# A change to a kernel

A Trainium2 kernel in Tile. Each change is traced through the code before it is run; then its result is given, and at the end why.

## The inputs

From the reference program:

~~~python
D_MODEL = 2048
BATCH = 1
SEQ = 256
DEPTH = 1
HEAD_DIM = 128
N_HEADS = D_MODEL // HEAD_DIM
N_KV_HEADS = 4
ROPE_DIM = HEAD_DIM // 4
ROPE_THETA = 500000.0
N_IDX_HEADS = 16
IDX_DIM = 64
IDX_ROPE_DIM = IDX_DIM // 4
TOPK_MAX = 256
Q_BLOCK = 128
D_RNN = (4 * D_MODEL // 3) // 256 * 256
LRU_BLOCKS = 16
LRU_BLOCK = D_RNN // LRU_BLOCKS
CONV_WIDTH = 4
LRU_C = 8.0
D_FF = (8 * D_MODEL // 3 + 255) // 256 * 256
LN_EPS = 1e-5
DN_ALPHA = (2.0 * DEPTH) ** 0.25
DN_BETA = (8.0 * DEPTH) ** -0.25
IN_WIDTHS = (N_HEADS * HEAD_DIM, N_KV_HEADS * HEAD_DIM, N_KV_HEADS * HEAD_DIM,
             N_IDX_HEADS * IDX_DIM, IDX_DIM, N_IDX_HEADS, D_RNN, D_RNN, 2 * D_MODEL)
IN_TOTAL = sum(IN_WIDTHS)
kernel_name = "hybrid_dsa_rglru_macaron_deepnorm"
_drawn_inputs = setup_inputs
def setup_inputs(seed: int = 0) -> dict:
    key = jax.random.key(seed)
    ks = jax.random.split(key, 24)
    f32 = jnp.float32
    L = DEPTH
    def nrm(k, shape, fan_in, mult=1.0):
        return jax.random.normal(k, shape, f32) * (fan_in ** -0.5) * mult
    def gain(k):
        return 1.0 + 0.02 * jax.random.normal(k, (L, D_MODEL), f32)
    def bias(k, n):
        return 0.02 * jax.random.normal(k, (L, n), f32)
    u = jax.random.uniform(ks[13], (L, D_RNN), f32, minval=0.9, maxval=0.999)
    s = u ** (1.0 / LRU_C)
    lru_lambda = jnp.log(s) - jnp.log1p(-s)
    return {
        "x": jax.random.normal(ks[0], (BATCH, SEQ, D_MODEL), f32),
        "positions": jnp.tile(jnp.arange(SEQ, dtype=jnp.int32)[None, :], (BATCH, 1)),
        "ffn1_w_in": nrm(ks[1], (L, D_MODEL, 2 * D_FF), D_MODEL),
        "ffn1_w_out": nrm(ks[2], (L, D_FF, D_MODEL), D_FF, DN_BETA),
        "ln1_g": gain(ks[3]),
        "ln1_b": bias(ks[4], D_MODEL),
        "w_in": nrm(ks[5], (L, D_MODEL, IN_TOTAL), D_MODEL),
        "conv_w": nrm(ks[6], (L, CONV_WIDTH, D_RNN), CONV_WIDTH),
        "conv_b": bias(ks[7], D_RNN),
        "lru_wa": nrm(ks[8], (L, LRU_BLOCKS, LRU_BLOCK, LRU_BLOCK), LRU_BLOCK),
        "lru_ba": bias(ks[9], D_RNN),
        "lru_wx": nrm(ks[10], (L, LRU_BLOCKS, LRU_BLOCK, LRU_BLOCK), LRU_BLOCK),
        "lru_bx": bias(ks[11], D_RNN),
        "lru_lambda": lru_lambda,
        "w_attn_branch": nrm(ks[12], (L, N_HEADS * HEAD_DIM, D_MODEL), N_HEADS * HEAD_DIM),
        "w_rnn_branch": nrm(ks[14], (L, D_RNN, D_MODEL), D_RNN),
        "w_out": nrm(ks[15], (L, D_MODEL, D_MODEL), D_MODEL, DN_BETA),
        "ln2_g": gain(ks[16]),
        "ln2_b": bias(ks[17], D_MODEL),
        "ffn2_w_in": nrm(ks[18], (L, D_MODEL, 2 * D_FF), D_MODEL),
        "ffn2_w_out": nrm(ks[19], (L, D_FF, D_MODEL), D_FF, DN_BETA),
        "ln3_g": gain(ks[20]),
        "ln3_b": bias(ks[21], D_MODEL),
    }
def setup_inputs(seed=0):
    import zlib
    import numpy as np
    out = dict(_drawn_inputs(seed))
    spreads = {}
    factors = {'ln1_g': 2.724,
     'conv_b': 4.052,
     'lru_ba': 45.345,
     'lru_bx': 34.224,
     'ln2_g': 2.877,
     'ln2_b': 2.797,
     'ln3_g': 8.268,
     'ln3_b': 7.957}
    for name, (base, spread) in spreads.items():
        noise = np.random.default_rng([zlib.crc32(name.encode()), seed]).standard_normal(out[name].shape)
        drawn = base * np.exp(spread * noise) if base else spread * noise
        out[name] = __import__('jax').numpy.asarray(drawn.astype(out[name].dtype))
    for name, factor in factors.items():
        out[name] = (out[name] * factor).astype(out[name].dtype)
    return out
~~~

## The kernel

This version passes the check below. Parts that the changes do not touch are left out, as marked.

~~~python
from collections import deque
from contextlib import ExitStack
import concourse.bass as bass
import concourse.tile as tile
from concourse import mybir
from concourse._compat import with_exitstack
F32 = mybir.dt.float32
F32R = mybir.dt.float32r
I32 = mybir.dt.int32
AF = mybir.ActivationFunctionType
OP = mybir.AluOpType
AX = mybir.AxisListType.X
P = 128
S = 256
D = 2048
FF = 5632
NK = D // P
NKF = FF // P
NB = 4
NBK = NKF // NB
# ... lines 21 to 26 left out
ALPHA = 2.0 ** 0.25
# ... lines 28 to 40 left out
for _k, _w in (("ln1_g", NK), ("ln1_b", NK), ("ln2_g", NK), ("ln2_b", NK), ("ln3_g", 4), ("ln3_b", 4), ("conv_w", 4 * NR),
               ("conv_b", NR), ("ba", NR), ("bx", NR), ("lam", NR)):
    COLS[_k] = (_n, _w)
# ... lines 44 to 49 stand in the diff
K0_BUFS = 4
K1_BUFS = 3
# ... lines 52 to 57 left out
QUARTERS = {"P1": 0, "Q5": 1, "P6": 3, "P2": 2}
ORDER = (0, 1, 3, 2)
BEFORE = {"Q5": ("P1", 0, 1), "P6": ("Q5", 0, 3), "Q4": ("P2", 0, 2)}
# ... lines 61 to 88 stand in the diff
    forms = [(f, q) for q in chunks for f in FORMS]
    lead = len(plain) - len(forms) if lead is None else lead
    plan, plain = plain[:lead], plain[lead:]
    for f in forms:
        plan += [f] + plain[:1]
        plain = plain[1:]
    return plan
MIXED = {"wG": {nb: mixed_plan(NK, (0,)) for nb in WGA},
         "wab": {nb: mixed_plan(NH, (0,), 2) for nb in WAB},
# ... lines 98 to 106 stand in the diff
LAG_LN = 3
WARM = 10
WARM_END = 13
PIECE = 1024
class Weights:
    def __init__(self, nc, pool, pieces, on_piece):
        self.nc, self.pool, self.on_piece = nc, pool, on_piece
# ... lines 114 to 119 stand in the diff
        self.done = set()
        self.hl = {}
        self.loaded = 0
        self.split = 0
        self.cur = -1
        self.limit = None
        self.step = PIECE
# ... lines 127 to 133 stand in the diff
    def load_to(self, i):
        nc = self.nc
# ... lines 136 to 147 stand in the diff
                    self.quarter[form[1], j] = t
            elif k not in self.raw:
                n = ap.shape[1]
                if form in QUADS.values():
                    t = [self.small(f"rq{self.loaded}_{j}") for j in range(4)]
                elif n == S:
                    t = self.pool.tile([P, 3 * P], F32, name=f"raw{self.loaded}", tag="at", bufs=2)
                else:
                    t = self.pool.tile([P, PIECE], F32, name=f"raw{self.loaded}", tag="raw", bufs=RAW_BUFS)
# ... lines 157 to 164 left out
                self.raw[k] = t
            self.loaded += 1
    def ahead(self, n=AHEAD):
        i = self.cur
        while n and i + 1 < len(self.pieces):
# ... lines 170 to 172 left out
    def add(self, q, i, j):
        v = self.quarter[q, i]
        self.nc.vector.tensor_tensor(v, v, self.quarter[q, j], op=OP.add)
# ... lines 176 to 182 stand in the diff
                    if (before, q) not in self.done:
                        return
                    self.done.remove((before, q))
                    self.add(q, a, b)
                    if f == "Q4":
# ... lines 188 to 193 stand in the diff
            t = self.quarter[q, 0]
        elif form == "Q3":
            t = self.quarter[q, 3]
        elif form == "P2":
            t = self.quarter[q, 2]
        else:
            t = self.quarter.pop((q, 1 if form == "P7" else 0))
        return t
    def small(self, name):
        return self.pool.tile([P, 512], F32, name=name, tag="u", bufs=U_BUFS)
    def quads(self, k, form):
        v = self.nc.vector
        b = self.raw[k]
        if form == QUADS["p1q3"]:
            t = self.sums[k] = [self.small(f"wq{self.split}_{j}") for j in range(2)]
# ... lines 209 to 220 left out
    def split_to(self, i, step=None):
        nc = self.nc
        step = step or self.step
        while self.split <= min(i, len(self.pieces) - 1):
            form = self.pieces[self.split][1]
            self.load_to(self.split)
            k = self.key(self.split)
            n = self.size(self.split)
            if n == S:
                h, l = (self.pool.tile([P, S], F32R, name=f"{c}{self.split}", tag="t", bufs=T_BUFS) for c in ("wh", "wl"))
            else:
                h = self.pool.tile([P, PIECE], F32R, name=f"wh{self.split}", tag="wh", bufs=HL_BUFS)
                l = self.pool.tile([P, PIECE], F32R, name=f"wl{self.split}", tag="wl", bufs=HL_BUFS)
            if form in QUADS.values():
                parts = [(b, *(x[:, f * 512:(f + 1) * 512] for x in (h, l)))
                         for f, b in enumerate(self.quads(k, form))]
            elif form:
                src = self.wide(self.split, *form)
                parts = [(src, h, l)]
            else:
                parts = [tuple(x[:, q:min(n, q + step)] for x in (self.raw[k], h, l)) for q in range(0, n, step)]
            for src, hp, lp in parts:
# ... lines 243 to 249 stand in the diff
                    self.quarter.pop((q, 3))
                self.done.add(form)
            elif form in LASTS:
                del self.raw[k]
            self.split += 1
    def unit(self, n):
        if self.cur < 0 or self.off == self.size(self.cur):
            self.hl.pop(self.cur, None)
# ... lines 258 to 262 left out
            self.on_piece()
# ... lines 264 to 268 left out
class Background:
    def __init__(self):
        self.lanes = {}
    def add(self, lane, gen, width=1):
        self.lanes.setdefault(lane, [deque(), [], width])[0].append(gen)
    def step(self):
        for lane in list(self.lanes):
            queue, active, width = self.lanes[lane]
            for g in list(active):
                if next(g, StopIteration) is StopIteration:
                    active.remove(g)
            if len(active) < width and queue:
                g = queue.popleft()
                if next(g, StopIteration) is not StopIteration:
                    active.append(g)
    def busy(self, lane):
        return lane in self.lanes and bool(self.lanes[lane][0] or self.lanes[lane][1])
    def drain(self, *lanes):
        while any(self.busy(l) for l in lanes):
            self.step()
class Lazy:
    def __init__(self, n, per, make, ahead=1):
        self.n, self.per, self.make, self.ahead = n, per, make, ahead
        self.tiles = []
        self.made = 0
        self.halves = None
    def __len__(self):
        return self.n
    def __getitem__(self, k):
        while self.made < min(self.n // self.per, k // self.per + 1 + self.ahead):
            self.tiles += self.make(self.made)
            self.made += 1
        return self.tiles[k]
@with_exitstack
def tile_layer(ctx, tc, x_fm, x_tm, pos, f1a, f1o, wA, wki, wB, wG, lru, lru_x, wab, wrb, wo, f2a, f2o,
# ... lines 304 to 309 stand in the diff
    count = [0]
    def name(s):
        count[0] += 1
        return f"{s}{count[0]}"
    def U(s="u", dt=F32):
        return pool.tile([P, 512], dt, name=name(s), tag="u", bufs=U_BUFS)
    def UHL(s):
        return U(s, F32R).rearrange("p (a t) -> p a t", a=2)
    def T1(s="t"):
        return pool.tile([P, S], F32, name=name(s), tag="t", bufs=T_BUFS)
    def SM(n, s="s", dt=F32):
        return pool.tile([P, 32], dt, name=name(s), tag="sm", bufs=19)[:, :n]
    def C(shape, s, dt=F32):
        return pool.tile(shape, dt, name=s)
    def CB():
        return psum.tile([P, 512], F32, name=name("mm"), tag="mm", bufs=2)
    def OB():
        return psum.tile([P, 512], F32, name=name("ob"), tag="ob", bufs=2)
# ... lines 328 to 333 left out
        return [CB(), CB()] if turn[0] else [OB(), OB()]
    def BP():
# ... lines 336 to 348 stand in the diff
                s, nb, i = next(fills)
                k = NB * s + i
# ... lines 351 to 357 stand in the diff
        ap = {}
        for f, k in plan:
            if f == "c":
                pieces.append((w[:, k * 512:k * 512 + PIECE], None))
            else:
                if k not in ap:
                    ap[k] = w[:, k * 2048:(k + 1) * 2048]
                pieces.append((ap[k], QUADS[f]))
    def blocks(key, w, order):
        for nb in order:
            if nb in MIXED[key]:
                mixed(w[nb], MIXED[key][nb])
            else:
                plain([w[nb]])
    a_order = (6, 7, None, 4, 5, 0, 1, 2, 3)
    ffn_pieces(f1a, f1o, 1)
    for b in a_order:
        plain([wki if b is None else wA[b]])
# ... lines 376 to 378 left out
    for i in range(NR + LAG):
        if i < NR:
            plain([wB[RX + i], wB[RG + i]])
        if i == NR:
            plain([wG[4]])
        if i >= LAG:
            g, c = divmod(i - LAG, TPG)
            plain([lru[g][:, c * 2 * P:(c + 1) * 2 * P]])
    plain(wG[4 + nb] for nb in range(1, 4))
# ... lines 388 to 394 stand in the diff
    tri = C([P, P], "tri")
    G.memset(tri, 0.0)
# ... lines 397 to 400 left out
    def split_x(k2):
        r = []
        for c in range(2):
            src = xraw[k2][:, c * S:(c + 1) * S]
            hl = UHL("xs")
            A.activation(hl[:, 0], src, AF.Copy)
            V.tensor_tensor(hl[:, 1], src, hl[:, 0], op=OP.subtract)
            r.append(hl)
# ... lines 409 to 414 left out
    for _ in range(WARM):
        T.matmul(warm[:, :P], tri, tri, start=True, stop=True)
    cols = C([P, NCOLS], "cols")
# ... lines 418 to 421 left out
    G.iota(jp, pattern=[[1, P]], base=0, channel_multiplier=-1)
# ... lines 423 to 438 left out
        V.tensor_scalar(ident, jp, 0.0, None, op0=OP.is_equal)
# ... lines 440 to 446 left out
        V.tensor_tensor(tmp, tri, ident, op=OP.mult)
        V.tensor_reduce(own, tmp, axis=AX, op=OP.add)
        V.tensor_scalar(tri, tri, own, NEG, op0=OP.is_gt, op1=OP.mult)
# ... lines 450 to 485 left out
        V.tensor_tensor(ya, lam, n, op=OP.max)
        V.tensor_scalar(ya, ya, 86.0, None, op0=OP.min)
        V.tensor_scalar(n, ya, 1.4426950408889634, 12582912.0, op0=OP.mult, op1=OP.add)
        V.tensor_scalar(n, n, 12582912.0, None, op0=OP.subtract)
        yield
        r = SM(NR)
        V.scalar_tensor_tensor(r, n, 0.693359375, ya, op0=OP.mult, op1=OP.subtract)
# ... lines 493 to 503 left out
        V.tensor_tensor(e, e, bi.bitcast(F32), op=OP.mult)
        z = SM(NR)
        z2 = SM(NR)
        V.tensor_scalar(z, e, 2.0, None, op0=OP.add)
        V.reciprocal(z, z)
        V.tensor_tensor(z, z, e, op=OP.mult)
        V.tensor_tensor(z2, z, z, op=OP.mult)
# ... lines 511 to 516 left out
        V.tensor_tensor(q, q, z, op=OP.mult)
        V.scalar_tensor_tensor(q, q, 2.0, y, op0=OP.mult, op1=OP.add)
        V.tensor_scalar(sp2, q, LRU_C / 4, None, op0=OP.mult)
        V.tensor_scalar(sp4, q, -LRU_C / 2, None, op0=OP.mult)
    xs = Lazy(NK, 2, split_x, 0)
# ... lines 522 to 532 left out
    xs.ahead = 2
# ... lines 534 to 539 left out
    def left(src, forms, k, new=None):
# ... lines 541 to 549 left out
        V.tensor_tensor(l, s, h, op=OP.subtract)
        forms[k] = h, l
    def left_x(forms):
        for _ in range(7):
# ... lines 554 to 560 left out
    xf = {}
    bg.add("main", later(first_consts(), W.last.ins))
    bg.add("main", later(left_x(xf), W.last.ins))
    Y = [[None] * 4 for _ in range(2)]
    def load_x():
        for _ in range(9):
            yield
        for nb in range(4):
            for t in range(2):
                Y[t][nb] = U("y")
                nc.sync.dma_start(Y[t][nb], x_tm[t * P:(t + 1) * P, nb * 512:(nb + 1) * 512])
            ready.add(nb)
            yield
    bg.add("y", load_x())
    def row(v, nb, s):
        t = U(s)
# ... lines 577 to 583 stand in the diff
        for nb in range(4):
            gr, br = row(g, nb, "gr"), row(b, nb, "br")
            yield
            for t in range(2):
                y = Y[t][nb]
# ... lines 589 to 597 stand in the diff
        return v.rearrange("p (b c h) -> p b c h", h=2, c=4)
    def mmB(ps, x, w, first, last):
        T.matmul(ps, w[0], turns(x.rearrange("p a t -> p (a t)")), start=first, stop=False)
        T.matmul(ps[:, :S], w[1], turns(x[:, 0]), start=False, stop=last)
    def blockB(x):
        ps = MM()
        for k in range(len(x)):
            mmB(ps, x[k], W.unit(P), k == 0, k == len(x) - 1)
        return ps
    def three(ps, xh, xl, w, start, stop, seeded=False):
        h, l = (v.rearrange("p (a h c) -> p a c h", h=2, c=P) for v in w)
        T.matmul(ps, xh, h, start=start, stop=False, skip_group_check=seeded)
        T.matmul(ps, xh, l, start=False, stop=False, skip_group_check=seeded)
        T.matmul(ps, xl, h, start=False, stop=stop, skip_group_check=seeded)
    def tokens(ps, x, t, w, start, stop, seeded=False):
# ... lines 613 to 615 left out
        ln, x.halves = x.halves, None
        W.step = 512
        base = W.cur + 1
        W.limit = base + AHEAD
# ... lines 620 to 626 left out
        W.step = PIECE
# ... lines 628 to 631 left out
        W.limit = None
    def blockF(x, forms, plan, bank):
        c = e = None
        seen = set()
        last = {f: i for i, (f, k) in enumerate(plan)}
        top = max(last["c"], last.get("p2", 0)), max(last["c"], last.get("q4p6", 0))
        first = next(k for f, k in plan if f == "c")
        for i, (form, k) in enumerate(plan):
# ... lines 640 to 674 left out
    def sop(forms, q, i):
        return lambda r: tuple(v[:, i * P:(i + 1) * P] for v in forms[2 * q + r])
# ... lines 677 to 684 stand in the diff
        def banks(t):
            if not c[t]:
                c[t] = [(CB, OB)[t]() for _ in range(2)]
            return c[t]
        def first(k, end):
            ws = [W.unit(512) for _ in range(2)]
            for t in range(2):
                for j in range(2):
                    tokens(banks(t)[j], x[k], t, ws[j], k == 0, k == NK - 1)
            for t in range(2 if end else 0):
                s = U("z")
                urgent(A.activation, s, c[t][0], AF.Silu)
                urgent(V.tensor_tensor, s, s, c[t][1], op=OP.mult)
                done(0, t, s)
        def plain(n, k, end):
# ... lines 700 to 716 stand in the diff
                     "Q4": ("E", xop(x, k, 1, 1)), "Q5": ("D", sop(forms, k, 0)), "P6": ("A", sop(forms, k, 1)),
                     "P7": ("A", sop(forms, k, 2))}[form]
            ps = bank[n]
# ... lines 720 to 722 left out
            for r in range(2):
                three(ps[b], *op(r), W.unit(512), new and r == 0, end and r == 1, form not in ("P1", "Q5"))
            if not end:
                return
            if form == "P1":
                ps["A"] = CB()
                urgent(A.activation, ps["A"], ps["B"], AF.Copy, scale=-1.0)
            elif form == "Q5":
                z[n]["d"] = U("zd")
                urgent(A.activation, z[n]["d"], ps["D"], AF.Copy)
            elif form == "P6":
                z[n]["u"] = U("zu")
                urgent(A.activation, z[n]["u"], ps["A"], AF.Copy)
            elif form == "P7":
                ps["E"] = CB()
                urgent(A.activation, ps["E"], ps["A"], AF.Copy, scale=-1.0)
        skip = 0
# ... lines 740 to 746 stand in the diff
            if form == "o":
                fill()
            elif n == 0:
                first(k, end)
            elif form == "c":
# ... lines 752 to 757 stand in the diff
        p1, p6, p7, q5 = e[0][:, :S], e[0][:, S:], e[1][:, :S], e[1][:, S:]
        z, w, f = U("zm"), U("wm"), U("fm")
# ... lines 760 to 768 left out
        V.tensor_tensor(w, w, f, op=OP.add)
        return [[v[:, t * S:(t + 1) * S] for v in (z, w)] for t in range(2)]
    def column_block(x, forms, plan):
        if plan:
            return blockM(x, forms, plan)
# ... lines 774 to 777 left out
    def form_task(x, forms, k, new):
        f = U("f")
        for c in range(2):
            hl = x[2 * k + c]
            V.tensor_tensor(f[:, c * S:(c + 1) * S], hl[:, 0], hl[:, 1], op=OP.add)
        left(f, forms, k, new)
        yield
    def make_forms(x, new):
        forms = {}
# ... lines 787 to 789 left out
    def blockA(x, ps=None, finish=None, lag=0, ln=None, banks=None):
        seeded = ps is not None
        ps = ps or banks or pair()
# ... lines 793 to 803 left out
        for k0, k1 in ranges:
# ... lines 805 to 817 left out
    def sumB(ps, s=None):
# ... lines 819 to 826 left out
        return V.tensor_tensor(turns(dst), ordered(src), turns(sub), op=OP.subtract)
    def split(dst, f):
        A.activation(dst[:, 0], f, AF.Copy)
        V.tensor_tensor(dst[:, 1], f, dst[:, 0], op=OP.subtract)
    stats = {}
    def new_stats():
        stats["st"] = [pool.tile([P, 24], F32, name=name("st"), tag="st", bufs=2) for _ in range(2)]
    class Norm:
        last = False
        eps = 4.0 * EPS
        def chain(self, t):
# ... lines 838 to 841 left out
            V.tensor_scalar(ve, mv[:, 1:2], self.eps, None, op0=OP.add)
            G.tensor_tensor(r, ve, mhalf, op=OP.pow)
# ... lines 844 to 850 stand in the diff
            self.hs.halves = self
        def half(self, t):
            with tc.high_priority():
                self.emit(t)
        def emit(self, t):
            if t == 0:
                self.first = [UHL("hs") for _ in range(8)]
                self.f = [[U("f") for _ in range(2)] if self.forms is not None and nb in FAST else None
                          for nb in range(2)]
            for nb in range(2):
                self.norm(nb, t)
                ps = BP()
                for j in range(4):
                    T.transpose(ps[:, j * P:(j + 1) * P], Y[t][nb][:, j * P:(j + 1) * P], ident)
# ... lines 865 to 892 left out
        def block(self, nb):
# ... lines 894 to 896 left out
            hs = []
            for c2 in range(2):
                ps = BP()
                for c in range(2):
                    for t in range(2):
                        T.transpose(ps[:, c * S + t * P:c * S + (t + 1) * P],
                                    Y[t][nb][:, (2 * c2 + c) * P:(2 * c2 + c + 1) * P], ident)
                fast = self.forms is not None and nb in FAST
                fs = U("f") if fast else None
                for c in range(2):
                    hl = UHL("hs")
                    f = fs[:, c * S:(c + 1) * S] if fast else T1()
                    self.out(nb * 4 + c2 * 2 + c, hl, f, ps[:, c * S:(c + 1) * S])
                    hs.append(hl)
# ... lines 911 to 917 stand in the diff
        def __init__(self, g, b):
            self.g, self.b = g, b
        def product(self, x, sums):
            rows = [(row(self.g, nb, "gr"), row(self.b, nb, "br")) for nb in range(3)]
            ps = sums()
            with tc.manual_schedule():
                n = len(x)
                ws = []
                for k in range(n):
                    ws.append(W.unit(512))
# ... lines 928 to 931 left out
                self.turned(0)
                warm = BP()
                for _ in range(WARM_END):
# ... lines 935 to 955 left out
        def turned(self, t):
            ps = BP()
            for j in range(4):
                T.transpose(ps[:, j * P:(j + 1) * P], Y[t][3][:, j * P:(j + 1) * P], ident)
            o = U("o")
            for j in range(4):
                d, c = o[:, j * P:(j + 1) * P], ps[:, j * P:(j + 1) * P]
                A.activation(d, c, AF.Identity, scale=col("ln3_g", j), bias=col("ln3_b", j))
            nc.sync.dma_start(out[t, 3], o)
# ... lines 965 to 974 left out
    def columns(x, forms):
        n = len(x)
        turn[0] = 0
        for nb in range(3):
            banks = pair()
            if nb == 2:
                last = opened(pair())
            plan = MIXED["wo"].get(nb)
            if plan:
                ps = blockM(x, forms, plan, banks)
            else:
                for k in range(n):
                    w = W.unit(512)
# ... lines 988 to 991 left out
        return last
    def out_product(x, ln, ps):
        def end(t):
            with tc.high_priority():
                V.bn_stats(stats["st"][t][:, 18:24], ps[t])
                ln.chain(t)
# ... lines 998 to 1004 stand in the diff
                yield
            ps = BP()
            for k in range(NB):
                T.transpose(ps[:, k * P:(k + 1) * P], z[:, k * P:(k + 1) * P], ident)
            h, l = U("gh", F32R), U("gl", F32R)
            urgent(A.activation, h, ps, AF.Copy)
            urgent(V.tensor_tensor, l, ps, h, op=OP.subtract)
            g[n][t] = h, l
        def G(n, k):
            return lambda t: tuple(v[:, k * P:(k + 1) * P] for v in g[n][t])
        fills = deque(FILLS)
        open_ps = []
        def seed():
            s, nb, _ = fills[0]
            open_ps[:] = OB(), OB()
            assert nb in ready
            for t in range(2):
                A.activation(open_ps[t], Y[t][nb], AF.Copy, scale=2.0 if s else 2.0 * scale)
        def fill():
            if not open_ps:
                seed()
            s, nb, k0 = fills.popleft()
            for k in (k0, k0 + 1):
                w = W.unit(512)
                for t in range(2):
                    tokens(open_ps[t], G(s, k), t, w, False, k == NB - 1, True)
            if k0 + 2 == NB:
                for t in range(2):
                    A.activation(Y[t][nb], open_ps[t], AF.Copy, scale=0.5)
# ... lines 1034 to 1040 stand in the diff
        before = [G(NBK - 2, k) for k in range(NB)]
        def add(ps, x, first, stop):
            for k, v in enumerate(x):
                w = W.unit(512)
                for t in range(2):
                    tokens(ps[t], v, t, w, first and k == 0, stop and k == NB - 1)
        def sums():
            ps2 = [OB(), OB()]
            add(ps2, before, True, False)
            bg.drain("gate")
# ... lines 1051 to 1056 left out
            last = opened([CB(), CB()])
            add(ps2, final, False, True)
            summed(2, [[p] for p in ps2])
            return last
        if ln.last:
            ln.product(before + final, sums)
# ... lines 1063 to 1070 stand in the diff
    mpool = mixer.enter_context(tc.tile_pool(name="mx", bufs=1))
    def QG(s, dt=F32):
        return mpool.tile([P, 512], dt, name=name(s), tag="qg", bufs=6)
    def GA(s, dt=F32):
        return mpool.tile([P, 512], dt, name=name(s), tag="ga", bufs=8)
    qT, kT, v, qiT = [None] * 8, [None] * 2, [None] * 2, [None] * 4
    kiT = C([P, S], "kiT")
    wi = C([P, 2, NIH], "wi")
    bias, score = (pool.tile([P, 3 * P], F32, name=n, tag="at", bufs=2) for n in ("bias", "score"))
# ... lines 1080 to 1088 left out
        V.tensor_tensor(a, t1, cb, op=OP.mult)
        V.tensor_tensor(b, t2, sb, op=OP.mult)
        V.tensor_tensor(d, t2, cb, op=OP.mult)
        V.tensor_tensor(e, t1, sb, op=OP.mult)
        V.tensor_tensor(t1, a, b, op=OP.subtract)
        V.tensor_tensor(t2, d, e, op=OP.add)
# ... lines 1095 to 1125 left out
        ps = BP()
# ... lines 1127 to 1137 left out
        ps = BP()
# ... lines 1139 to 1179 left out
        V.tensor_scalar(bt, sc, TAKEN, NEG, op0=OP.not_equal, op1=OP.mult)
# ... lines 1181 to 1183 left out
    done = set()
    pair_T, parts = {}, {}
    def head(h):
# ... lines 1187 to 1191 left out
        ps = BP()
# ... lines 1193 to 1210 left out
        ps = BP()
# ... lines 1212 to 1224 left out
        V.tensor_tensor(queries(pl), src, queries(ph), op=OP.subtract)
# ... lines 1226 to 1230 left out
        ps = BP()
# ... lines 1232 to 1257 left out
        ps = blockA(hs)
# ... lines 1259 to 1272 left out
    ga, forms = [], None
    for nb in range(4):
        if WGA and nb == WGA[0]:
            forms = make_forms(hs, QG)
        ps = column_block(hs, forms, MIXED["wG"].get(nb))
# ... lines 1278 to 1281 left out
    bg.drain("rope", "qk", "head")
    forms = make_forms(ya, QG) if WAB else None
    for nb in range(4):
        ps = column_block(ya, forms, MIXED["wab"].get(nb))
# ... lines 1286 to 1325 left out
        for gate in range(2):
# ... lines 1327 to 1333 left out
        for gate in range(2):
# ... lines 1335 to 1337 left out
        for gate in range(2):
            T.matmul(ps[:, gate * S:(gate + 1) * S], w[:, (2 + gate) * P:(3 + gate) * P], x, start=not gate, stop=False)
    def strips(ps, tiles, w):
        for gate in range(2):
# ... lines 1342 to 1345 left out
    def lru_gates(i, ps):
# ... lines 1347 to 1354 left out
        last = A.activation(vw[:, :S], r, AF.Tanh, scale=sp2[:, i:i + 1], bias=sp2[:, i:i + 1])
# ... lines 1356 to 1358 left out
    def gates(nb, banks=None):
        ps = blockA(hs, banks=banks)
# ... lines 1361 to 1363 left out
    xgs, xcs, tiles, lxs, pairs = {}, {}, [], [], []
    for j in range(NR + LAG):
# ... lines 1366 to 1391 left out
        if j >= LAG:
# ... lines 1393 to 1399 left out
            if c == TPG - 1:
# ... lines 1401 to 1404 left out
                last = lru_gates(k, ps)
# ... lines 1406 to 1408 left out
    for nb in range(1, 4):
        gates(nb)
    hs = None
    bg.drain("rec")
    mg = [None] * NK
    def merged(nb):
        for _ in range(4):
            yield
        for c2 in range(2):
# ... lines 1418 to 1422 left out
            for c in range(2):
                hl = (GA if c2 == 0 else QG if nb < 3 else U)("mg", F32R).rearrange("p (a t) -> p a t", a=2)
                split(hl, ps[:, c * S:(c + 1) * S])
                mg[4 * nb + 2 * c2 + c] = hl
            yield
    forms, mforms = make_forms(yr, U) if WRB else None, None
    for nb in range(4):
        if WO and nb == 3:
            mforms = make_forms(mg, U)
        ps = column_block(yr, forms, MIXED["wrb"].get(nb))
        for t in range(2):
            d = gr[nb][t]
            for o, p in matched(d, ps[t]):
                V.scalar_tensor_tensor(o, o, 1.0, p, op0=OP.add, op1=OP.mult)
# ... lines 1437 to 1458 stand in the diff
        return w
    def f_out(w):
        return c(w.reshape(NKF, P, 4, 2, P, 2).transpose(2, 1, 0, 3, 5, 4)).reshape(4, P, NKF * 512)
    def a_blocks(w):
        nk, n = w.shape[0] // P, w.shape[1] // 512
        return c(w.reshape(nk, P, n, 2, P, 2).transpose(2, 1, 0, 3, 5, 4)).reshape(n, P, nk * 512)
# ... lines 1465 to 1468 left out
    def quartered(key, w):
        for nb, plan in MIXED[key].items():
            for q in {k for f, k in plan if f in FORMS}:
                v = w[nb, :, q * 2048:(q + 1) * 2048]
                v[:] = c(v.reshape(P, 2, 4, 256).transpose(0, 2, 1, 3)).reshape(P, 2048)
        return w
# ... lines 1475 to 1477 left out
    xs = slots(x[0])
# ... lines 1479 to 1486 left out
    for g in range(GRP):
# ... lines 1488 to 1490 left out
        for m in (wa, wx):
# ... lines 1492 to 1494 left out
            d.append(diag.reshape(P, P))
        lr.append(np.stack(u, 1).reshape(P, -1))
        lx.append(np.concatenate([m[g, n, :P, P:] for m in (wa, wx) for n in range(4)] + d, axis=1))
    def pc(vec, n):
        return vec.reshape(n, P).T
    cols = np.concatenate([pc(ln1_g[0], NK), pc(ln1_b[0], NK), pc(ln2_g[0], NK), pc(ln2_b[0], NK), pc(ln3_g[0, 1536:], 4), pc(ln3_b[0, 1536:], 4)]
                          + [pc(regrouped(conv_w[0, k]), NR) for k in range(4)]
                          + [pc(regrouped(a[0]), NR) for a in (conv_b, lru_ba, lru_bx, lru_lambda)], axis=1)
# ... lines 1503 to 1513 stand in the diff
    import numpy as np
    import concourse.bacc as bacc
    from concourse.bass_utils import run_bass_kernel_spmd
    arrays = _layout(**{k: np.asarray(v) for k, v in inputs.items()})
    nc = bacc.Bacc("TRN2", target_bir_lowering=False, num_devices=1)
    args = [nc.dram_tensor(k, a.shape, mybir.dt.from_np(a.dtype), kind="ExternalInput").ap()
            for k, a in arrays.items()]
    args.append(nc.dram_tensor("out", (2, 4, P, 512), F32, kind="ExternalOutput").ap())
# ... lines 1522 to 1527 left out
    return y.reshape(S // 8, 2, 4, D).transpose(0, 2, 1, 3).reshape(1, S, D)
~~~

## The check

Each version is built for the chip and then run in the instruction-level simulator with its race detector on. The run must end, and the outputs must be finite and agree with the reference within bounds. A version can fail by a data race, a semaphore race, a deadlock, NaN or inf, wrong values, a read of memory that it has not written, or a refusal by the build. The simulator fills memory that was never written with NaN and refuses most reads of bytes that still belong to an earlier tile. Tile gives a tile its slot at its first write; tiles of one tag take their slots in the order in which the code first writes them, while other ready work may be reordered; a deadlock over slots is found when the kernel is built.

## Change 1, to the kernel above

~~~diff
--- before.py
+++ after.py
@@ -44,6 +44,7 @@
     _n += _w
 NCOLS = _n
 LAG = 2
+PRE_STEPS = 2
 U_BUFS = 49
 T_BUFS = 8
 RAW_BUFS = 6
@@ -61,28 +62,39 @@
 SUMS = 2
 PIECE = 1024
 FAST = (1, 2, 3)
+MADE = {1: (1,), **{n: (0, 3) for n in range(2, 8)}}
 WGA, WAB, WRB, WO = (), (0, 1, 2, 3,), (0, 1, 2, 3,), (0, 1, 2,)
 STEADY = ("o H P6 o Q3 P6 Q3 o P6 o Q3 P2 o P7 o P7 "
           "P7 P2 P2 c Q4 o Q4 h c Q4 h o h c h h c")
 EARLY = ("c c c c c c c c c c c c c c c c",
-         "P1 P1 Q5 Q5 P6 Q3 P6 Q3 o o P2 P7 o P7 o P2 c o c o c Q4 c Q4 c h c h c h c h h c")
+         "P1 P1 Q5 Q5 P6 Q3 P6 Q3 o o P2 P7 o P7 o P2 c o c o c Q4 c Q4 c h c h c h c h h c h h")
+FOUR = ("o H P6 o P6 Q3 P6 P6 o Q3 o P7 Q3 P7 o P7 Q3 P7 P2 o P2 Q4 h P2 o Q4 h h P2 o Q4 h h Q4 h h")
 LAST = "o H o P6 Q3 P6 Q3 o o P6 Q3 P2 P7 P7 P7 P2 P2 c Q4 Q4 c Q4 c c o o"
-def wide_plan():
+def chunks(layer, n):
+    if n == 0:
+        return ()
+    if n == 1:
+        return FAST[:2]
+    return (1, 0, 2, 3) if layer == 2 and len(MADE.get(n, ())) == 2 else FAST
+def wide_plan(layer):
     def fast(n):
-        return FAST[:2] if n == 1 else FAST
+        return chunks(layer, n) if n < NBK else ()
     def group(n, *items):
         return [(n, f, fast(n)[i]) for f, i in items if i < len(fast(n))]
     def head(n):
-        return group(n, ("P1", 0), ("Q5", 0), ("P1", 1), ("Q5", 1), ("P1", 2), ("Q5", 2)) if n < NBK else []
+        return group(n, *((f, i) for i in range(4) for f in ("P1", "Q5")))
+    def steps(n):
+        return LAST if n == NBK - 1 else EARLY[n] if n < 2 else FOUR if len(fast(n)) == 4 else STEADY
     plan = []
     for n in range(NBK):
         fill = [(n, "o", 0)]
-        h = head(n + 1)
-        plain = [(n, "c", k) for k in range(NK) if n == 0 or k // 4 not in fast(n)]
+        h = head(n + 1)[:-1]
+        plain = [(n, "c", k) for k in range(NK) if k // 4 not in fast(n)]
         left = {}
-        for f in (LAST if n == NBK - 1 else EARLY[n] if n < 2 else STEADY).split():
+        for f in steps(n).split():
             i = left[f] = left.get(f, -1) + 1
-            plan += fill if f == "o" else plain[i:i + 1] if f == "c" else h[i:i + 1] if f == "h" else head(n)[5:] if f == "H" else group(n, (f, i))
+            plan += (fill if f == "o" else plain[i:i + 1] if f == "c" else h[i:i + 1] if f == "h"
+                     else head(n)[-1:] if f == "H" else group(n, (f, i)))
     return plan
 def mixed_plan(n, chunks, lead=None):
     plain = [("c", k) for q in range(n // 4) if q not in chunks for k in (4 * q, 4 * q + 2)]
@@ -98,9 +110,13 @@
          "wrb": {nb: mixed_plan(NR, (0,)) for nb in WRB},
          "wo": {nb: mixed_plan(NK, (0,)) for nb in WO}}
 FILLS = [(n, nb, k) for n in range(NBK - 1) for nb in range(4 if n < NBK - 2 else 2) for k in (0, 2)]
-PLAN = wide_plan()
-assert sum(f == "o" for _, f, _ in PLAN) == len(FILLS), (sum(f == "o" for _, f, _ in PLAN), len(FILLS))
-assert len(set(PLAN)) == len(PLAN) - sum(f == "o" for _, f, _ in PLAN) + len({n for n, f, _ in PLAN if f == "o"})
+PLANS = {layer: wide_plan(layer) for layer in (1, 2)}
+for _layer, _plan in PLANS.items():
+    _own = [p for p in _plan if p[1] != "o"]
+    assert len(_plan) - len(_own) == len(FILLS)
+    assert len(set(_own)) == len(_own)
+    assert set(_own) == {(n, f, k) for n in range(NBK) for k in chunks(_layer, n) for f in ("P1", "P2", "Q3", "Q4", "Q5", "P6", "P7")} | {
+        (n, "c", k) for n in range(NBK) for k in range(NK) if k // 4 not in chunks(_layer, n)}
 FINAL = ((2, NKF - 2 * NB, NKF - NB), (0, NKF - NB, NKF), (1, NKF - NB, NKF), (2, NKF - NB, NKF),
          (3, NKF - 2 * NB, NKF))
 LAG_T, LAG_T0 = 2, 5
@@ -114,6 +130,8 @@
         self.fast_pool = None
         self.pieces = pieces
         self.raw = {}
+        self.made = {}
+        self.bufs = K0_BUFS, K1_BUFS
         self.sums = {}
         self.quarter = {}
         self.added = 0
@@ -127,7 +145,9 @@
         self.off = 0
     def key(self, i):
         ap, form = self.pieces[i]
-        return id(ap) if form else i
+        return id(ap) if form and not isinstance(form, tuple) else i
+    def wide_form(self, form):
+        return isinstance(form, tuple) and form[1] not in self.made
     def size(self, i):
         ap, form = self.pieces[i]
         return ap.shape[1] if not form else 512 if form == QUADS["p2"] else PIECE
@@ -136,12 +156,12 @@
         while self.loaded <= min(i, len(self.pieces) - 1):
             ap, form = self.pieces[self.loaded]
             k = self.key(self.loaded)
-            if isinstance(form, tuple):
+            if self.wide_form(form):
                 if form[0] in QUARTERS:
                     j = QUARTERS[form[0]]
                     if j < 2:
                         t = self.fast_pool.tile([P, PIECE], F32, name=f"k{j}_{self.loaded}", tag=f"k{j}",
-                                                bufs=(K0_BUFS, K1_BUFS)[j])
+                                                bufs=self.bufs[j])
                     else:
                         t = self.pool.tile([P, PIECE], F32, name=f"raw{self.loaded}", tag="raw", bufs=RAW_BUFS)
                     nc.sync.dma_start(t, ap)
@@ -176,7 +196,7 @@
     def sums_to(self, i):
         while self.added <= min(i, self.loaded - 1):
             form = self.pieces[self.added][1]
-            if isinstance(form, tuple):
+            if self.wide_form(form):
                 f, q = form
                 if f in BEFORE:
                     before, a, b = BEFORE[f]
@@ -188,6 +208,8 @@
                         self.quarter.pop((q, 2))
             self.added += 1
     def wide(self, i, form, q):
+        if q in self.made:
+            return self.raw.pop(i)
         self.sums_to(i)
         assert self.added > i
         if form in ("P1", "Q5", "P6"):
@@ -243,7 +265,7 @@
                 nc.scalar.activation(hp, src, AF.Copy)
                 self.last = nc.vector.tensor_tensor(lp, src, hp, op=OP.subtract)
             self.hl[self.split] = (h, l)
-            if isinstance(form, tuple):
+            if self.wide_form(form):
                 f, q = form
                 if f == "Q3":
                     self.add(q, 1, 3)
@@ -304,6 +326,7 @@
                cols_d, ln1_g, ln1_b, ln2_g, ln2_b, ln3_g, ln3_b, out):
     nc = tc.nc
     pool = ctx.enter_context(tc.tile_pool(name="sb", bufs=1))
+    dram = ctx.enter_context(tc.tile_pool(name="dr", bufs=1, space=bass.MemoryType.DRAM))
     psum = ctx.enter_context(tc.tile_pool(name="ps", bufs=1, space=bass.MemoryType.PSUM))
     ctx.enter_context(tc.manual_schedule(engines={mybir.EngineType.PE, mybir.EngineType.SP, mybir.EngineType.Pool}))
     V, A, T, G = nc.vector, nc.scalar, nc.tensor, nc.gpsimd
@@ -336,13 +359,15 @@
         return psum.tile([P, 512], F32, name=name("bp"), tag="bp", bufs=4)
     bg = Background()
     pieces = []
+    made = {(2, n, k): {f: dram.tile([P, PIECE], F32, name=f"{f}_{n}_{k}", tag=f"{f}_{n}_{k}") for f in ("Q5", "P6", "P7", "Q4")}
+            for n in MADE for k in MADE[n]}
     def plain(aps):
         for ap in aps:
             for o in range(0, ap.shape[1], PIECE):
                 pieces.append((ap[:, o:min(ap.shape[1], o + PIECE)], None))
     def ffn_pieces(fa, fo, layer):
         fills = iter(FILLS)
-        for n, f, k in PLAN:
+        for n, f, k in PLANS[layer]:
             if f == "c":
                 pieces.append((fa[n][:, k * PIECE:(k + 1) * PIECE], None))
             elif f == "o":
@@ -351,7 +376,10 @@
                 pieces.append((fo[nb][:, k * 512:k * 512 + PIECE], None))
             else:
                 o = k * 4 * PIECE + ORDER.index(QUARTERS.get(f, 0)) * PIECE
-                pieces.append((fa[n][:, o:o + PIECE], (f, (layer, n, k))))
+                if f == "Q3" and (layer, n, k) in made:
+                    o = k * 4 * PIECE + ORDER.index(3) * PIECE
+                ap = made.get((layer, n, k), {}).get(f)
+                pieces.append((fa[n][:, o:o + PIECE] if ap is None else ap, (f, (layer, n, k))))
         for nb, k0, k1 in FINAL:
             plain([fo[nb][:, k0 * 512:k1 * 512]])
     def mixed(w, plan):
@@ -388,7 +416,12 @@
     blocks("wrb", wrb, range(4))
     blocks("wo", wo, range(4))
     ffn_pieces(f2a, f2o, 2)
-    W = Weights(nc, pool, pieces, bg.step)
+    pre = Background()
+    def on_piece():
+        bg.step()
+        pre.step()
+    W = Weights(nc, pool, pieces, on_piece)
+    W.made = made
     fast_pool = ExitStack()
     W.fast_pool = fast_pool.enter_context(tc.tile_pool(name="f1", bufs=1))
     xraw = [U("x") for _ in range(NK // 2)]
@@ -577,7 +610,8 @@
         G.dma_start(t, bass.AP(tensor=v.tensor, offset=v.offset + nb * 512, ap=[[0, P], [1, 512]]))
         return t
     ready = set()
-    def residual(g, b):
+    spilled = {}
+    def residual(g, b, spill):
         ready.clear()
         for _ in range(4):
             yield
@@ -589,9 +623,48 @@
                 V.scalar_tensor_tensor(y, y, ALPHA, gr, op0=OP.mult, op1=OP.mult)
                 yield
                 V.scalar_tensor_tensor(y, br, ALPHA, y, op0=OP.mult, op1=OP.add)
+                if spill:
+                    spilled[t, nb] = dram.tile([P, 512], F32, name=name("ys"), tag=f"ys{t}{nb}")
+                    G.dma_start(spilled[t, nb], y)
+                    Y[t][nb] = None
                 if t:
                     ready.add(nb)
                 yield
+    def unspill():
+        for (t, nb), d in spilled.items():
+            Y[t][nb] = U("y")
+            G.dma_start(Y[t][nb], d)
+    def presums():
+        while len(spilled) < 8:
+            yield
+        waiting = deque()
+        def load(n, k, h):
+            t = {}
+            for j in ORDER:
+                t[j] = U("pm")
+                o = (k * 4 + ORDER.index(j)) * PIECE + h * 512
+                G.dma_start(t[j], f2a[n][:, o:o + 512])
+            waiting.append((n, k, h, t))
+        def form():
+            n, k, h, t = waiting.popleft()
+            for f, d, a, b in (("Q5", 0, 0, 1), ("P7", 1, 1, 3), ("P6", 3, 0, 3), ("Q4", 2, 3, 2)):
+                V.tensor_tensor(t[d], t[a], t[b], op=OP.add)
+                yield
+                while not lane["on"]:
+                    yield
+                G.dma_start(made[2, n, k][f][:, h * 512:(h + 1) * 512], t[d])
+                for _ in range(PRE_STEPS - 1):
+                    yield
+        for n in sorted(MADE):
+            for k in MADE[n]:
+                for h in range(2):
+                    load(n, k, h)
+                    yield
+                    if len(waiting) > 1:
+                        yield from form()
+        while waiting:
+            yield from form()
+    lane = {"on": True}
     def turns(v):
         return v.rearrange("p (b h c) -> p b c h", h=2, c=4)
     def ordered(v):
@@ -677,8 +750,14 @@
     def urgent(f, *args, **kw):
         with tc.high_priority():
             f(*args, **kw)
-    def blocksW(x, forms, fill, done):
-        last = {(n, f): i for i, (n, f, k) in enumerate(PLAN)}
+    def blocksW(x, forms, fill, done, layer):
+        plan = PLANS[layer]
+        last = {(n, f): i for i, (n, f, k) in enumerate(plan)}
+        ends = {}
+        for (n, f), i in last.items():
+            if f != "o":
+                for t in (0, 1) if f in ("P1", "P2", "Q3", "Q5", "P6", "c") else (1,):
+                    ends[n, t] = max(ends.get((n, t), 0), i)
         bank = {n: {} for n in range(NBK)}
         z = {n: {} for n in range(NBK)}
         c = [None, None]
@@ -700,17 +779,19 @@
             ws = [W.unit(512) for _ in range(2)]
             for t, j, b in ((0, 0, "B"), (0, 1, "D"), (1, 1, "A"), (1, 0, "E")):
                 tokens(bank[n][b], x[k], t, ws[j], False, end, True)
-            if end:
-                v, ps = z[n], bank[n]
-                s = [U("zs"), U("zs")]
-                urgent(A.activation, s[0], ps["B"], AF.Silu)
-                urgent(A.activation, s[1], ps["E"], AF.Silu)
-                urgent(V.tensor_tensor, v["d"], ps["A"], v["d"], op=OP.add)
-                urgent(V.tensor_tensor, v["u"], ps["D"], v["u"], op=OP.add)
-                urgent(V.tensor_tensor, v["u"], v["u"], s[0], op=OP.mult)
-                done(n, 0, v["u"])
-                urgent(V.tensor_tensor, v["d"], v["d"], s[1], op=OP.mult)
-                done(n, 1, v["d"])
+        def join(n, ts):
+            v, ps = z[n], bank[n]
+            s = {t: U("zs") for t in ts}
+            for t in ts:
+                urgent(A.activation, s[t], ps["BE"[t]], AF.Silu)
+            for t in ts[::-1]:
+                r = v["ud"[t]]
+                urgent(V.tensor_tensor, r, ps["DA"[t]], r, op=OP.add)
+            for t in ts:
+                r = v["ud"[t]]
+                urgent(V.tensor_tensor, r, r, s[t], op=OP.mult)
+                done(n, t, r)
+            if 1 in ts:
                 del bank[n], z[n]
         def product(n, form, k, end):
             b, op = {"P1": ("B", xop(x, k, 0, 0)), "P2": ("B", xop(x, k, 1, 0)), "Q3": ("D", sop(forms, k, 3)),
@@ -740,7 +821,7 @@
         if getattr(x, "halves", None):
             eager(x, banks)
             skip = 4
-        for i, (n, form, k) in enumerate(PLAN):
+        for i, (n, form, k) in enumerate(plan):
             end = i == last[n, form]
             if i < skip:
                 continue
@@ -752,6 +833,10 @@
                 plain(n, k, end)
             else:
                 product(n, form, k, end)
+            if n and form != "o":
+                ts = [t for t in range(2) if i == ends[n, t]]
+                if ts:
+                    join(n, ts)
     def blockM(x, forms, plan, ps=None):
         ps = iter(ps or pair())
         c, e = blockF(x, forms, plan, lambda: next(ps))
@@ -844,7 +929,8 @@
             self.mv.append(mv[:, 0:1])
             self.r.append(r)
     class InnerNorm(Norm):
-        def __init__(self, gk, bk, g, b, forms=None):
+        def __init__(self, gk, bk, g, b, forms=None, spill=False):
+            self.spill = spill
             self.gk, self.bk, self.g, self.b = gk, bk, g, b
             self.hs = Lazy(NK, 4, self.block)
             self.forms = forms
@@ -911,7 +997,7 @@
                 if fast:
                     bg.add("left", self.left(fs, 2 * nb + c2))
             if nb == 3:
-                bg.add("main", residual(self.g, self.b))
+                bg.add("main", residual(self.g, self.b, self.spill))
             return hs
     class OuterNorm(Norm):
         last = True
@@ -998,7 +1084,7 @@
             A.activation(Y[t][3], ps[t], AF.Copy)
         blockA(x, ps, lambda ps: end(0), LAG_LN, ln)
         end(1)
-    def ffn(x, forms, ln, scale=1.0):
+    def ffn(x, forms, ln, layer, scale=1.0):
         g = [[None, None] for _ in range(NBK)]
         def turned(n, t, z, lag):
             for _ in range(lag):
@@ -1034,7 +1120,7 @@
                 open_ps.clear()
                 if fills:
                     seed()
-        blocksW(x, forms, fill, lambda n, t, z: bg.add("gate", turned(n, t, z, LAG_T if n else LAG_T0), 2))
+        blocksW(x, forms, fill, lambda n, t, z: bg.add("gate", turned(n, t, z, LAG_T if n else LAG_T0), 2), layer)
         new_stats()
         turn[0] = 1
         final = [G(NBK - 1, k) for k in range(NB)]
@@ -1063,8 +1149,9 @@
         else:
             bg.add("main", later(angles(), W.last.ins))
             out_product(before + final, ln, sums())
-    ln = InnerNorm("ln1_g", "ln1_b", ln1_g, ln1_b)
-    ffn(xs, xf, ln, ALPHA)
+    ln = InnerNorm("ln1_g", "ln1_b", ln1_g, ln1_b, spill=True)
+    ffn(xs, xf, ln, 1, ALPHA)
+    pre.add("pre", presums())
     hs = ln.hs
     fast_pool.close()
     mixer = ExitStack()
@@ -1437,22 +1524,34 @@
             V.tensor_tensor(d, d, ga[nb][t], op=OP.add)
         bg.add("merge", merged(nb))
     yr = None
+    while pre.busy("pre"):
+        pre.step()
+    unspill()
     new_stats()
     ln = InnerNorm("ln2_g", "ln2_b", ln2_g, ln2_b, {})
     out_product(mg, ln, columns(mg, mforms))
     mg = None
     mixer.close()
     W.fast_pool = ctx.enter_context(tc.tile_pool(name="f2", bufs=1))
-    ffn(ln.hs, ln.forms, OuterNorm(ln3_g, ln3_b))
+    W.bufs = K0_BUFS - 1, K1_BUFS - 1
+    def FM(s, dt=F32):
+        return W.fast_pool.tile([P, 512], dt, name=name(s), tag="fm", bufs=4)
+    def delayed(n, gen):
+        for _ in range(n):
+            yield
+        yield from gen
+    for k in range(2):
+        bg.add("late", delayed(4 if k else 26, form_task(ln.hs, ln.forms, k, FM)))
+    ffn(ln.hs, ln.forms, OuterNorm(ln3_g, ln3_b), 2)
 def _layout(x, positions, ffn1_w_in, ffn1_w_out, ln1_g, ln1_b, w_in, conv_w, conv_b, lru_wa, lru_ba,
             lru_wx, lru_bx, lru_lambda, w_attn_branch, w_rnn_branch, w_out, ln2_g, ln2_b, ffn2_w_in,
             ffn2_w_out, ln3_g, ln3_b):
     import numpy as np
     def c(a):
         return np.ascontiguousarray(a)
-    def f_in(w):
+    def f_in(w, layer):
         w = c(w.reshape(NK, P, 2, NBK, 2, P, 2).transpose(3, 1, 0, 2, 4, 6, 5)).reshape(NBK, P, NK * PIECE)
-        for n, f, q in PLAN:
+        for n, f, q in PLANS[layer]:
             if f == "P1":
                 v = w[n, :, q * 4 * PIECE:(q + 1) * 4 * PIECE]
                 v[:] = v.reshape(P, 2, 4, 512)[:, :, list(ORDER)].transpose(0, 2, 1, 3).reshape(P, 4 * PIECE)
@@ -1503,11 +1602,11 @@
     return dict(
         x_fm=c(xs.reshape(S, NK, P).transpose(2, 1, 0)).reshape(P, NK * S), x_tm=xs,
         pos=c(slots(positions[0]).reshape(2, P).T),
-        f1a=f_in(ffn1_w_in[0]), f1o=f_out(ffn1_w_out[0]), wA=a_blocks(w[:, :4096]),
+        f1a=f_in(ffn1_w_in[0], 1), f1o=f_out(ffn1_w_out[0]), wA=a_blocks(w[:, :4096]),
         wki=c(ki.reshape(NK, P, P).transpose(1, 0, 2)).reshape(P, 2048), wB=b_blocks(np.concatenate([regrouped(w[:, o:o + RNN]) for o in (4176, 4176 + RNN)], axis=1)),
         wG=quartered("wG", a_blocks(w[:, 4176 + 2 * RNN:])),
         lru=c(np.stack(lr)), lru_x=c(np.stack(lx)), wab=quartered("wab", a_blocks(w_attn_branch[0])), wrb=quartered("wrb", a_blocks(regrouped(w_rnn_branch[0].T).T)),
-        wo=quartered("wo", a_blocks(w_out[0])), f2a=f_in(ffn2_w_in[0]), f2o=f_out(ffn2_w_out[0]), cols_d=c(cols),
+        wo=quartered("wo", a_blocks(w_out[0])), f2a=f_in(ffn2_w_in[0], 2), f2o=f_out(ffn2_w_out[0]), cols_d=c(cols),
         ln1_g=c(ln1_g[0]), ln1_b=c(ln1_b[0]), ln2_g=c(ln2_g[0]), ln2_b=c(ln2_b[0]),
         ln3_g=c(ln3_g[0]), ln3_b=c(ln3_b[0]))
 def kernel(**inputs):
~~~

### Trace

1. The diff, in order.
 - Constants: `PRE_STEPS`, `MADE`, `FOUR`, a longer `EARLY[1]`, `chunks`, and `wide_plan(layer)` giving `PLANS`, with asserts.
 - `Weights`: `made`, `bufs`, `wide_form`; made pieces are keyed by index and go through tag `raw`; `k0`/`k1` take `self.bufs[j]`.
 - A DRAM pool `dr`, tiles `made[2, n, k][f]` of [128, 1024], and `ffn_pieces` choosing them.
 - A second `Background` named `pre`, stepped in `on_piece`.
 - `residual(..., spill)`, `unspill`, `presums`: `u` slots, Pool DMAs, VectorE adds.
 - `blocksW(..., layer)` with `ends` and `join`, splitting the closing of PSUM banks A, B, D, E by t.
 - The tail: drain `pre`, `unspill`, `W.bufs = K0_BUFS - 1, K1_BUFS - 1`, tag `fm` with 4 buffers, two late form tasks, layer 2.
 - `_layout`: `f_in(w, layer)`.

2. Do the plan asserts hold? `FILLS` has 9·8 + 4 = 76 entries. The "o" counts are EARLY[1] 6, STEADY 8, FOUR 8, LAST 6. Layer 1 gives 6 + 8·8 + 6 = 76. Layer 2 gives 6 + 6·8 (n = 2..7) + 2·8 (n = 8, 9) + 6 = 76. FOUR has four each of P6, Q3, P7, P2, Q4, seven h and one H, which matches a head of 8. EARLY[1] has seven h and nine c against eight plain pieces, so the ninth slice is empty. STEADY has five h, one H, four c and three of each form. Both sets are covered; the asserts pass.

3. Are the precomputed sums the right ones? The old path makes Q5 = q0+q1, P6 = that + q3, P7 = q1+q3 and Q4 = P6 + q2. `presums` does t0 = t0+t1, then t1 = t1+t3, then t3 = t0+t3, then t2 = t3+t2. Each reads its operands before they are overwritten, and the values match. The address `(k * 4 + ORDER.index(j)) * PIECE + h * 512` follows the permutation in `f_in`, applied to every chunk with a P1 in `PLANS[2]`. Closed.

4. Are the DRAM tiles written before they are read? The `made` writes are all emitted by `while pre.busy("pre")`, ahead of the `wo` product. The first made read is in layer 2, n = 1, 16 pieces into that layer. Since completion order is not queue order, a dependency is needed; both sides are tile accesses, so Tile places the wait. The spilled Y takes the same route: the store follows the last `scalar_tensor_tensor`, and `unspill` precedes `columns`. Closed.

5. Does `presums` overrun tag `u`? It holds at most two loads of four tiles, eight in all, after the eight Y tiles are given up; `unspill` takes eight back after the drain. The total does not grow there.

6. Does `join` read the right banks? t = 0 uses B, D and z["u"], complete after P1, P2, Q3, Q5, P6 and c. t = 1 uses A, E and z["d"] and deletes the entries. In FOUR, P2(3) precedes Q4(3), so t = 0 closes first; in STEADY both close on the last c. In FOUR the seventh h, the last P1, requests A of n+1 after Q4(3) has closed A and E of n. The allocation of B and D is left out. The printed part agrees.

7. Do forms 0 and 1 exist before their use? Chunk 0 first needs them at Q5(1), the fourth h of step n = 1, after more than 40 pieces. The late tasks start after 26 steps, then 4 more. The tile requests inside `left` are left out, so the fit of `fm` cannot be counted completely.

8. What do the smaller `bufs` do? `K0_BUFS = 4` and `K1_BUFS = 3`, so layer 2 has three `k0` and two `k1` slots. A `k0` tile (quarter 0) lives from the P1 load to the Q4 split. A `k1` tile (quarter 1) lives from the Q5 load, through `self.add(q, 1, 3)` at the end of the Q3 split, until `self.quarter.pop((q, 1 ...))` at P7.

9. Trips through the tags in layer 2.
 - n = 1: only chunk 2 is unmade, so one `k1`.
 - n = 2..7: chunks (1, 0, 2, 3), with 0 and 3 made; chunks 1 and 2 use two `k1` slots. Those two fit.
 - n = 8: `MADE` ends at `range(2, 8)`, so `MADE.get(8, ())` is empty and `chunks(2, 8)` returns `FAST` = (1, 2, 3). None is made, so `wide_form` is true for all three.

10. Does `k0` with three slots survive n = 8 and 9? Three P1 tiles of n = 8 are live. P1(0) of n = 9 comes after Q4(0) and Q4(1) of n = 8, and P1(1) after Q4(2). Each slot is freed by pieces earlier in the plan. Closed.

11. Does `k1` with two slots survive n = 8? Its head is P1(0), Q5(0), P1(1), Q5(1), P1(2), Q5(2). Step n = 7 issues the first five as h, so Q5(0) and Q5(1) fill both slots once n = 7's own two have been freed at its P7s. Step n = 8 starts `o H P6 o Q3 P6 Q3 o P6 o Q3 P2 o P7`. H is Q5(2), which requests a third `k1` tile. The oldest, for chunk 1, is released only after P7(0), twelve pieces after H.

12. Could that release come early? P7(0) needs q1 + q3, and q3 for chunk 1 is loaded by P6(0), directly after H. The load is `nc.sync.dma_start(t, ap)`, and SP is in the `manual_schedule` engine set, so its program order is kept. The Q5(2) DMA waits for a slot, the P6(0) DMA stands behind it on SP, the q3 add needs P6(0), and the slot needs that add and the P7 split. That is a cycle. Prefetch depth does not alter it, because `load_to` issues pieces in the same order. Layer 1 has three `k1` slots for the same three live tiles, which the count fills exactly.

13. Weighing. The plan asserts, sums, DRAM ordering and bank joins close. The `k1` cycle is certain on every schedule at layer 2, n = 8, and a deadlock over slots is found when the kernel is built, ahead of any value. The left-out lines of `left` could add only a further problem. The forecast is a deadlock over tag `k1`.

Verdict before the run: it deadlocks (chance of passing: 4 in 100).

### Result

The version deadlocked.

~~~text
DeadlockException: Deadlock detected!
Tile k1_973_19974 (needed by I-19975, InstDMACopy from kernel.py::167) is waiting for a slot of tag 'k1' of pool 'f2' (bufs=2); all of that tag's slots are held by k1_964_19845, k1_969_19917.
Tile ob1383_20162 (needed by I-20164, InstActivation from kernel.py::1108) is waiting for a slot of tag 'ob' of pool 'ps' (bufs=2); all of that tag's slots are held by ob1372_20023, ob1373_20024.
If the tiles on a line above must be live at the same time, raise bufs= for their tag or give some of them another tag.
  line 1621, in kernel: with tile.TileContext(nc) as tc:
~~~

## Trying a fix

Steps 11 and 12 found it: with bufs=2, `k1_973` is H of n = 8, and `k1_964` and `k1_969` are Q5(0) and Q5(1). The `ob` line is likely a consequence. `MADE` stops before 8, so n = 9 repeats the slip; one made chunk in each leaves two `k1` tiles.

~~~diff
--- before.py
+++ after.py
@@ -63,5 +63,5 @@
 PIECE = 1024
 FAST = (1, 2, 3)
-MADE = {1: (1,), **{n: (0, 3) for n in range(2, 8)}}
+MADE = {1: (1,), **{n: (0, 3) for n in range(2, 8)}, 8: (1,), 9: (1,)}
 WGA, WAB, WRB, WO = (), (0, 1, 2, 3,), (0, 1, 2, 3,), (0, 1, 2,)
 STEADY = ("o H P6 o Q3 P6 Q3 o P6 o Q3 P2 o P7 o P7 "
~~~

`chunks` still returns `FAST` for 8 and 9, so plans and asserts stand, and only chunks 2 and 3 take `k1`. Pool `f2` stays at 28 KiB, equal to the mixer's `qg` and `ga`; a third `k1` slot would make 32. `presums` gains two chunks but still holds eight `u` tiles, and the drain finishes it. The risks are made pieces crowding `raw`, and an unseen `fm` or `u` shortage behind the first fault. Chance of passing: 80 in 100.

The patched version deadlocked.

~~~text
DeadlockException: Deadlock detected!
Tile k1_1039_21082 (needed by I-21083, InstDMACopy from kernel.py::167) is waiting for a slot of tag 'k1' of pool 'f2' (bufs=2); all of that tag's slots are held by k1_1031_20963, k1_1035_21025.
Tile ob1440_21260 (needed by I-21262, InstActivation from kernel.py::1108) is waiting for a slot of tag 'ob' of pool 'ps' (bufs=2); all of that tag's slots are held by ob1431_21114, ob1432_21115.
If the tiles on a line above must be live at the same time, raise bufs= for their tag or give some of them another tag.
  line 1621, in kernel: with tile.TileContext(nc) as tc:
~~~

### A second try, on top of the first

The first try fell short: n = 8 and 9 now pass, and the same slip shows at n = 10. Its premise that n = 9 was the last step was wrong. `NKF` is 44, so `NBK` is 11. STEADY has 33 pieces; with H of n = 8 at 973, H of n = 10 is 973 + 66 = 1039, the waiting `k1_1039`. The holders `k1_1031` and `k1_1035` are Q5(0) and Q5(1) of n = 10, issued as the second and fourth h of n = 9. `MADE` has no entry for 10, so all three chunks are loaded raw. LAST frees a slot only at P7(0), behind the P6(0) load that waits on SP behind H. The `ob` line is likely a consequence again. A made chunk for n = 10 removes the third tile.

~~~diff
--- before.py
+++ after.py
@@ -63,5 +63,5 @@
 PIECE = 1024
 FAST = (1, 2, 3)
-MADE = {1: (1,), **{n: (0, 3) for n in range(2, 8)}, 8: (1,), 9: (1,)}
+MADE = {1: (1,), **{n: (0, 3) for n in range(2, 8)}, 8: (1,), 9: (1,), 10: (1,)}
 WGA, WAB, WRB, WO = (), (0, 1, 2, 3,), (0, 1, 2, 3,), (0, 1, 2,)
 STEADY = ("o H P6 o Q3 P6 Q3 o P6 o Q3 P2 o P7 o P7 "
~~~

Every step from 1 to 10 now leaves at most two raw `k1` chunks, and n = 10 is the last, so no third tile is requested. `chunks(2, 10)` remains `FAST`, so `LAST`, the layout and the asserts are unchanged. Pool `f2` does not grow, and `presums` keeps its eight `u` tiles. The made path already built through n = 9. What remains is a value or race fault that no run has reached yet, since both stopped in the build. Chance of passing: 86 in 100.

The patched version passed the check.

The pass confirms that one made chunk at each of n = 8, 9 and 10 removes the deadlock; that both `ob` waits went with it agrees with reading them as consequences. No entry was tested alone, and the patched version was not run on a chip. The patch cures the fault and keeps the smaller `W.bufs`. It gives up some economy: three more chunks need DRAM tiles, Pool DMAs and VectorE additions in `presums`.

## Why change 1 failed

A tile waits until a slot of its tag is free, as the messages put it. A wait is endless when the release stands behind the waiting load on a queue kept in written order, which `manual_schedule` makes of SP. Before the change `K1_BUFS = 3` gave the three raw chunks of each step from n = 2 on three slots. `W.bufs` took one away in layer 2, though `MADE` still left three raw chunks at n = 8, 9 and 10.

On a chip. The build stops while the instructions are being ordered, so no program exists and nothing reaches a chip.

The trace in hindsight. The forecast was right, and by the real cause. Steps 8, 9, 11 and 12 decided it. Their count was made for n = 8 alone; the same head with three unmade chunks returns at n = 9 and n = 10, and the second run stopped at n = 10. A count over all of `range(NBK)` would have shown it.

Step 4 is false in one number: "16 pieces into that layer". The first two pieces of n = 1 are P1s, read from `f2a`; the first read of a made tile is Q5 of chunk 1, with 18 pieces before it. Its conclusion is unaffected.

Step 6 is too general in one sentence. At n = 7 the next head has only six entries, so the last P1 of n = 8 is the fifth h, not the seventh, and it comes before Q4(3) of n = 7. This is not the fault: `STEADY` also places its fifth h ahead of the closing piece, and the patched version leaves the order of the plan unchanged.

Steps 6 and 7 rested partly on left-out lines, the allocation of B and D and the body of `left`. The patched version passed with both as they were.

To carry over. When a change lowers the buffers of a tag because some blocks now need fewer, count the live tiles in every block that the saving does not cover, up to the last one. Also check whether the load that would lead to a release stands behind the waiting one on a queue kept in written order.
